# A change to a kernel

A Trainium2 kernel in Tile for eight cores. Each change is traced through the code before it is run; then its result is given, and at the end why.

## The inputs

From the reference program:

~~~python
D_MODEL = 2048
BATCH = 1
SEQ = 256
DEPTH = 1
N_MIXERS = 2
N_A = (DEPTH + N_MIXERS - 1) // N_MIXERS
N_B = DEPTH // N_MIXERS
HEAD_DIM = 64
N_MAPS = D_MODEL // HEAD_DIM
DA_HEADS = N_MAPS // 2
DA_VDIM = 2 * HEAD_DIM
SW_Q_HEADS = N_MAPS
SW_KV_HEADS = 4
SW_WINDOW = 128
BLOCK = 128
NUM_BUCKETS = 32
MAX_DISTANCE = 128
D_FF = 5632
CONV_WIDTH = 3
EPS = 1e-6
kernel_name = "hybrid_diffattn_swa_sink_convffn"
_drawn_inputs = setup_float32
def setup_float32(seed: int = 0) -> dict:
    key = jax.random.key(0)
    ks = jax.random.split(key, 23)
    def nrm(k, shape, scale):
        return jax.random.normal(k, shape, jnp.float32) * scale
    da_w = 2 * DA_HEADS * 2 * HEAD_DIM + DA_HEADS * DA_VDIM
    sw_w = (SW_Q_HEADS + 2 * SW_KV_HEADS) * HEAD_DIM
    return {
        "x": nrm(ks[0], (BATCH, SEQ, D_MODEL), 1.0),
        "rel_table": nrm(ks[1], (NUM_BUCKETS, N_MAPS), 0.5),
        "attn_norm_g": 1.0 + nrm(ks[2], (DEPTH, D_MODEL), 0.02),
        "ffn_norm_g": 1.0 + nrm(ks[3], (DEPTH, D_MODEL), 0.02),
        "da_w_qkv": nrm(ks[4], (N_A, D_MODEL, da_w), D_MODEL ** -0.5),
        "da_w_o": nrm(ks[5], (N_A, DA_HEADS * DA_VDIM, D_MODEL), (DA_HEADS * DA_VDIM) ** -0.5),
        "da_q_gain": 1.0 + nrm(ks[6], (N_A, HEAD_DIM), 0.02),
        "da_k_gain": 1.0 + nrm(ks[7], (N_A, HEAD_DIM), 0.02),
        "da_lam_q1": nrm(ks[8], (N_A, HEAD_DIM), 0.1),
        "da_lam_k1": nrm(ks[9], (N_A, HEAD_DIM), 0.1),
        "da_lam_q2": nrm(ks[10], (N_A, HEAD_DIM), 0.1),
        "da_lam_k2": nrm(ks[11], (N_A, HEAD_DIM), 0.1),
        "da_sub_gain": 1.0 + nrm(ks[12], (N_A, DA_VDIM), 0.02),
        "sw_w_qkv": nrm(ks[13], (N_B, D_MODEL, sw_w), D_MODEL ** -0.5),
        "sw_w_o": nrm(ks[14], (N_B, SW_Q_HEADS * HEAD_DIM, D_MODEL), (SW_Q_HEADS * HEAD_DIM) ** -0.5),
        "sw_q_gain": 1.0 + nrm(ks[15], (N_B, HEAD_DIM), 0.02),
        "sw_k_gain": 1.0 + nrm(ks[16], (N_B, HEAD_DIM), 0.02),
        "sw_sinks": nrm(ks[17], (N_B, SW_Q_HEADS), 1.0),
        "ffn_w_in": nrm(ks[18], (DEPTH, D_MODEL, 2 * D_FF), D_MODEL ** -0.5),
        "ffn_conv_w": nrm(ks[19], (DEPTH, CONV_WIDTH, 2 * D_FF), CONV_WIDTH ** -0.5),
        "ffn_conv_b": nrm(ks[20], (DEPTH, 2 * D_FF), 0.02),
        "ffn_w_out": nrm(ks[21], (DEPTH, D_FF, D_MODEL), D_FF ** -0.5),
    }
def setup_float32(seed=0):
    import zlib
    import numpy as np
    out = dict(_drawn_inputs(seed))
    spreads = {}
    factors = {'ffn_norm_g': 4.816,
     'da_q_gain': 3.904,
     'da_k_gain': 4.201,
     'da_lam_k1': 8.0,
     'da_lam_q2': 8.0,
     'da_sub_gain': 4.448,
     'ffn_conv_b': 4.697}
    for name, (base, spread) in spreads.items():
        noise = np.random.default_rng([zlib.crc32(name.encode()), seed]).standard_normal(out[name].shape)
        drawn = base * np.exp(spread * noise) if base else spread * noise
        out[name] = __import__('jax').numpy.asarray(drawn.astype(out[name].dtype))
    for name, factor in factors.items():
        out[name] = (out[name] * factor).astype(out[name].dtype)
    return out
def setup_inputs():
    return {k: jnp.asarray(v).astype(jnp.bfloat16) for k, v in setup_float32(0).items()}
~~~

## The kernel

This version passes the check below.

~~~python
import numpy as np
import ml_dtypes
import concourse.bass as bass
import concourse.tile as tile
from concourse import mybir
BF = mybir.dt.bfloat16
F32 = mybir.dt.float32
F16 = mybir.dt.float16
ACTF = mybir.ActivationFunctionType
ALU = mybir.AluOpType
AX = mybir.AxisListType
EPS = 1e-6
LAM_INIT = 0.2
GROUPS = [list(range(8))]
OUTSTANDING = 5
def input_shard_spec():
    ax = ("core_a", "core_b", "hbm")
    return {
        "rel_table": (None, ax),
        "ffn_norm_g": (None, ax),
        "da_w_o": (None, None, ax),
        "ffn_w_out": (None, None, ax),
    }
def _onehot_rev():
    d = 255 - np.arange(256)
    df = np.maximum(d, 1).astype(np.float32)
    large = 16 + (np.log(df / np.float32(16)) / np.float32(np.log(8.0)) * np.float32(16)).astype(np.int32)
    b = np.where(d < 16, d, np.minimum(large, 31))
    oh = np.zeros((32, 256), np.float32)
    oh[b, np.arange(256)] = 1.0
    return oh.astype(ml_dtypes.bfloat16)
def kernel(tc, ins, outs):
    nc = tc.nc
    out = outs[0]
    x = ins["x"]
    wqkv = ins["da_w_qkv"]
    w_in = ins["ffn_w_in"]
    act = nc.scalar.activation
    mm = nc.tensor.matmul
    SYNC = mybir.DependencyInfo(mybir.DependencyClass.Sync, mybir.DependencyReason.DATA)
    from contextlib import ExitStack
    with ExitStack() as es:
        sb = es.enter_context(tc.sbuf_pool(name="sb", bufs=1))
        wk2 = es.enter_context(tc.sbuf_pool(name="wk2", bufs=3))
        wp = es.enter_context(tc.sbuf_pool(name="wp", bufs=3))
        psz = es.enter_context(tc.psum_pool(name="psz", bufs=1))
        ps = es.enter_context(tc.psum_pool(name="ps", bufs=7))
        def bank(shape, dtype, name):
            return ps.tile(shape, dtype, name=name, tag="m")
        o_all = [[sb.tile([128, 8, 128], BF, name=f"o_all{t}{h}") for h in range(2)] for t in range(2)]
        h_all = [[sb.tile([128, 8, 128], BF, name=f"h_all{t}{cb}") for cb in range(2)] for t in range(2)]
        ssq_all = [sb.tile([8, 128], F32, name=f"ssq_all{t}") for t in range(2)]
        a_all = [[sb.tile([128, 8, 128], BF, name=f"a_all{j}_{t}") for t in range(2)] for j in range(5)]
        a_half = [sb.tile([128, 4, 128], BF, name=f"a_half_{t}") for t in range(2)]
        FIN = ((0, 0, 256), (1, 0, 192), (1, 192, 256))
        fin = [sb.tile([128, 8, 256], BF, name=f"fin{t}") for t in range(2)]
        landing = [fin[t][:, :, c0:c1] for t, c0, c1 in FIN]
        shared = [*o_all[0], *o_all[1], *h_all[0], *h_all[1], *ssq_all, *[b for a in a_all for b in a], *a_half]
        cc = es.enter_context(
            tc.collective(replica_groups=GROUPS, sems=len(shared) + len(FIN), shared_outs=[t[:] for t in shared] + [t[:] for t in fin])
        )
        sem_of = {id(t): s for t, s in zip(shared, cc.sems)}
        def gather_ap(s, dst, src, pattern="R p f -> S p R f", **kw):
            inc = cc.remote_dma_broadcast_einops(dst, src, remote_sem=s, repeat=pattern, **kw)
            cc.wait_inc(s, inc, acquire=[dst])
        def gather(dst, src, *args, **kw):
            gather_ap(sem_of[id(dst)], dst[:], src, *args, **kw)
        es.enter_context(tc.manual_schedule(engines={mybir.EngineType.PE, mybir.EngineType.SP, mybir.EngineType.Activation, mybir.EngineType.DVE}))
        ones = sb.tile([128, 256], BF, name="ones")
        nc.vector.memset(ones[:], 1.0)
        ident = sb.tile([128, 128], BF, name="ident")
        nc.gpsimd.memset(ident[:], 0.0)
        nc.gpsimd.affine_select(out=ident[:], in_=ident[:], compare_op=ALU.not_equal, fill=1.0, base=0, pattern=[[-1, 128]], channel_multiplier=1)
        anti = sb.tile([128, 128], BF, name="anti")
        nc.gpsimd.memset(anti[:], 0.0)
        nc.gpsimd.affine_select(out=anti[:], in_=anti[:], compare_op=ALU.not_equal, fill=1.0, base=-127, pattern=[[1, 128]], channel_multiplier=1)
        rows1 = sb.tile([32, 128], BF, name="rows1")
        nc.vector.memset(rows1[:], 0.0)
        zt = psz.tile([128, 512], F32, name="zt", tag="z")
        def warm(n, cols=256):
            for _ in range(n):
                mm(zt[:, 0:cols], lhsT=ones[:, 0:128], rhs=ones[:, 0:cols], start=True, stop=True)
        nc.scalar.dma_start(out=rows1[0:16, :], in_=ins["attn_norm_g"][0, :].rearrange("(k p) -> k p", p=128))
        stream = []
        gate = []
        def load(dst, src):
            d = nc.sync.dma_start(out=dst, in_=src)
            if len(stream) >= OUTSTANDING:
                tc.add_manual_dep(d.ins, stream[-OUTSTANDING].ins.name, SYNC, reason="pace the weight stream")
            for g in gate:
                tc.add_manual_dep(d.ins, g.ins.name, SYNC, reason="leave the DMA engines to the exchange")
            stream.append(d)
        x_sb = [sb.tile([128, 2048], BF, name=f"x{t}") for t in range(2)]
        wq_sb, wk_sb, wv_sb = [wp.tile([128, 16, 256], BF, name=n, tag="w") for n in ("wq", "wk", "wv")]
        def load_x(t, hf):
            load(x_sb[t][:, hf * 1024:(hf + 1) * 1024], x[0, t * 128:(t + 1) * 128, hf * 1024:(hf + 1) * 1024])
        load_x(0, 0)
        stream.append(nc.scalar.dma_start(out=x_sb[0][:, 1024:], in_=x[0, 0:128, 1024:]))
        rel_sb = sb.tile([32, 4], BF, name="rel_sb")
        nc.scalar.dma_start(out=rel_sb[:], in_=ins["rel_table"][:, :])
        oh_d = nc.inline_tensor(_onehot_rev(), name="onehot_rev")
        oh = sb.tile([32, 256], BF, name="oh")
        nc.scalar.dma_start(out=oh[:], in_=oh_d[:, :])
        nc.scalar.preload_act_table_set("natural_log_exp_and_others")
        pid = nc.sync.partition_id()
        def load_w(w_sb, base, cs=range(4)):
            for c in cs:
                load(
                    w_sb[:, c * 4:(c + 1) * 4, :],
                    wqkv[0, c * 512:(c + 1) * 512, bass.ds(pid * 256 + base, 256)].rearrange("(k p) n -> p k n", p=128),
                )
        gr_d = nc.dram_tensor("gr_scratch", [4, 384], BF)
        gr_sb = sb.tile([4, 384], BF, name="gr_sb")
        btoe = sb.tile([128, 4, 256], BF, name="btoe")
        xs = sb.tile([128, 2, 256], BF, name="xs")
        winH = sb.tile([128, 16, 128], BF, name="winH")
        wo_sb = sb.tile([128, 16, 256], BF, name="wo")
        wo_v = ins["da_w_o"][0].rearrange("(k p) n -> p k n", p=128)
        winA = sb.tile([128, 16, 512], BF, name="winA")
        winB = sb.tile([128, 16, 896], BF, name="winB")
        w_in_v = w_in[0].rearrange("(k p) n -> p k n", p=128)
        wout_t = [wp.tile([128, 16, 256], BF, name=f"wout{j}", tag="w") for j in range(3)]
        wout_sb = [wout_t[j // 2][:, (j % 2) * 8:(j % 2) * 8 + 8, :] for j in range(5)]
        wouth_sb = wout_t[2][:, 8:12, :]
        w_out_v = ins["ffn_w_out"][0].rearrange("(r c) n -> c r n", c=704)
        def weights():
            for c in range(4):
                yield wo_sb[:, c * 4:(c + 1) * 4, :], wo_v[:, c * 4:(c + 1) * 4, :]
            for w_sb, off, n, width in ((winA, 0, 4, 256), (winB, 256, 2, 448)):
                for k in range(0, 16, n):
                    for g in range(2):
                        yield w_sb[:, k:k + n, g * width:(g + 1) * width], w_in_v[:, k:k + n, bass.ds(pid * 704 + g * 5632 + off, width)]
            for j in range(5):
                for q in range(2):
                    yield wout_sb[j][:, q * 4:(q + 1) * 4], w_out_v[j * 128:(j + 1) * 128, q * 4:(q + 1) * 4]
                    if j < 4:
                        r = j * 2 + q
                        yield wouth_sb[r * 16:(r + 1) * 16], ins["ffn_w_out"][0, r * 704 + 640:(r + 1) * 704].rearrange("(a p) n -> p a n", a=4)
        rest = weights()
        def load_next(n):
            for _, (dst, src) in zip(range(n), rest):
                load(dst, src)
        load_w(wq_sb, 0)
        rows1b = sb.tile([32, 128], BF, name="rows1b")
        nc.gpsimd.memset(rows1b[:], 0.0)
        for k, nm in ((0, "da_q_gain"), (1, "da_k_gain")):
            nc.gpsimd.dma_start(out=rows1b[k:k + 1, :].rearrange("o (t d) -> o t d", t=2), in_=ins[nm][0:1, :].unsqueeze(1).broadcast_to([1, 2, 64]))
        nc.gpsimd.dma_start(out=rows1b[2:3, :], in_=ins["da_sub_gain"][0:1, :])
        nc.gpsimd.dma_start(out=rows1b[3:5, :], in_=ins["ffn_norm_g"][0, :].rearrange("(k p) -> k p", p=128))
        lam_in = sb.tile([1, 4, 64], BF, name="lam_in")
        for k, nm in enumerate(("da_lam_q1", "da_lam_k1", "da_lam_q2", "da_lam_k2")):
            nc.gpsimd.dma_start(out=lam_in[:, k, :], in_=ins[nm][0:1, :])
        gpid = nc.gpsimd.partition_id()
        rows2 = sb.tile([64, 128], BF, name="rows2")
        nc.vector.memset(rows2[:], 0.0)
        cw, cb_ = ins["ffn_conv_w"], ins["ffn_conv_b"]
        for g in range(2):
            for tap in range(3):
                nc.gpsimd.dma_start(out=rows2[g * 20 + tap * 5: g * 20 + tap * 5 + 5, :], in_=cw[0, tap, bass.ds(gpid * 704 + g * 5632, 640)].rearrange("(j c) -> j c", c=128))
            nc.gpsimd.dma_start(out=rows2[g * 20 + 15:g * 20 + 20, :], in_=cb_[0, bass.ds(gpid * 704 + g * 5632, 640)].rearrange("(j c) -> j c", c=128))
            nc.gpsimd.dma_start(out=rows2[40:43, g * 64:(g + 1) * 64], in_=cw[0, :, bass.ds(gpid * 704 + g * 5632 + 640, 64)])
            nc.gpsimd.dma_start(out=rows2[43:44, g * 64:(g + 1) * 64], in_=cb_[0:1, bass.ds(gpid * 704 + g * 5632 + 640, 64)])
        bones = sb.tile([128, 128], BF, name="bones")
        nc.vector.memset(bones[:], 0.0)
        nc.vector.memset(bones[0:64, 0:64], 1.0 / 64)
        nc.vector.memset(bones[64:128, 64:128], 1.0 / 64)
        ones_f = sb.tile([8, 128], F32, name="ones_f")
        nc.vector.memset(ones_f[:], 1.0 / 2048)
        eps_t = sb.tile([128, 2], F32, name="eps_t")
        nc.vector.memset(eps_t[:, 0:1], EPS)
        nc.vector.memset(eps_t[:, 1:2], EPS * EPS)
        ones_v = sb.tile([128, 128], BF, name="ones_v")
        nc.vector.memset(ones_v[:], 1.0 / 128)
        nc.vector.memset(gr_sb[:], -1e30)
        ones_1 = sb.tile([1, 128], F32, name="ones_1")
        nc.vector.memset(ones_1[:], 1.0)
        conv_in = [sb.tile([128, 258], BF, name=f"conv_in{i}") for i in range(11)]
        for t_ in conv_in:
            nc.vector.memset(t_[:, 0:2], 0.0)
        cols1 = sb.tile([128, 32], F32, name="cols1")
        xT = [sb.tile([128, 16, 128], BF, name=f"xT{t}") for t in range(2)]
        scr = sb.tile([128, 1024], BF, name="scr")
        ssq4 = sb.tile([128, 2, 2], F32, name="ssq4")
        msx = sb.tile([128, 2], F32, name="msx")
        rx = sb.tile([128, 2], F32, name="rx")
        emx = sb.tile([128, 2, 128], BF, name="emx")
        def x_tr(t, c):
            pt = bank([128, 4, 128], BF, "pt")
            for k in range(4):
                nc.tensor.transpose(pt[:, k, :], x_sb[t][:, (c * 4 + k) * 128:(c * 4 + k + 1) * 128], ident[:])
            return pt
        def x_ev(t, c, pt, on_act):
            if on_act:
                for k in range(4):
                    act(xT[t][:, c * 4 + k, :], pt[:, k, :], ACTF.Copy, scale=cols1[:, c * 4 + k:c * 4 + k + 1])
            else:
                nc.vector.tensor_tensor(xT[t][:, c * 4:(c + 1) * 4, :], pt[:], cols1[:, c * 4:(c + 1) * 4].unsqueeze(2).broadcast_to([128, 4, 128]), ALU.mult)
        def x_squares(t, hfs=(0, 1)):
            for hf in hfs:
                act(scr[:], x_sb[t][:, hf * 1024:(hf + 1) * 1024], ACTF.Square, accum_out=ssq4[:, hf, t:t + 1])
        scr2 = sb.tile([128, 1024], BF, name="scr2")
        def x_squares_dve(t, hf):
            xs_ = x_sb[t][:, hf * 1024:(hf + 1) * 1024]
            nc.vector.tensor_tensor_reduce(scr2[:], xs_, xs_, 1.0, 0.0, ALU.mult, ALU.add, ssq4[:, hf, t:t + 1])
        def x_stats(t):
            c = slice(t, t + 1)
            nc.vector.tensor_scalar(msx[:, c], ssq4[:, 0, c], ssq4[:, 1, c], 1.0 / 2048, ALU.add, ALU.mult)
            nc.vector.tensor_scalar(emx[:, t, :], ones[:, 0:128], msx[:, c], EPS, ALU.mult, ALU.mult)
        def rsqrt(dst, src, eps=EPS):
            act(dst, src, ACTF.Ln, bias=eps_t[:, 0:1] if eps == EPS else eps_t[:, 1:2])
            act(dst, dst, ACTF.Exp, scale=-0.5)
        def proj(dst, w_sb, t, kts):
            for kt in kts:
                for h in range(2):
                    mm(dst[:, h, :], lhsT=w_sb[:, kt, h * 128:(h + 1) * 128], rhs=xT[t][:, kt, :], start=kt == 0 and h == 0, stop=kt == 15 and h == 1)
        pvv = [None, None]
        def proj_v(t, kts):
            for kt in kts:
                mm(pvv[t][:], lhsT=xT[t][:, kt, :], rhs=wv_sb[:, kt, :], start=kt == 0, stop=kt == 15)
        v_sb = [sb.tile([128, 256], BF, name=f"v_sb{t}") for t in range(2)]
        def v_copy(t):
            nc.vector.tensor_scalar(v_sb[t][:], pvv[t][:], rx[:, t:t + 1], None, ALU.mult)
        class Norm:
            def __init__(self, acc, t, gain, nm):
                self.acc, self.t, self.gain, self.nm = acc, t, gain, nm + str(t)
            def square(self):
                self.sq = sb.tile([128, 2, 128], BF, name="sq" + self.nm)
                act(self.sq[:], self.acc[:], ACTF.Square)
            def var(self):
                self.pv = bank([128, 2, 128], F32, "pv" + self.nm)
                mm(self.pv[:], lhsT=bones[:], rhs=self.sq[:], start=True, stop=False)
                for h in range(2):
                    mm(self.pv[:, h, :], lhsT=emx[:, self.t, :], rhs=ident[:], start=False, stop=h == 1)
            def rstd(self):
                self.rs = sb.tile([128, 2, 128], F32, name="rs" + self.nm)
                rsqrt(self.rs[:], self.pv[:], EPS * EPS)
            def scale(self):
                n_ = sb.tile([128, 2, 128], F16, name="n" + self.nm)
                nc.vector.scalar_tensor_tensor(n_[:], self.acc[:], gains[:, self.gain:self.gain + 1], self.rs[:], ALU.mult, ALU.mult)
                return n_
        qn, kn = [None, None], [None, None]
        sc = [None, None]
        def score_bias(b):
            sc[b] = [bank([128, 2, 128 * (b + 1)], F32, f"s{b}_{m}") for m in range(2)]
            for m in range(2):
                for h in range(2):
                    mm(sc[b][m][:, h, :], lhsT=anti[:], rhs=btoe[:, 2 * h + m, 128 * (1 - b):256], start=h == 0, stop=False)
        def scores(b):
            for h in range(2):
                for kb in range(b + 1):
                    for m in range(2):
                        r = slice(m * 64, m * 64 + 64)
                        mm(sc[b][m][:, h, kb * 128:(kb + 1) * 128], lhsT=qn[b][r, h, :], rhs=kn[kb][r, h, :], start=False, stop=h == 1 and kb == b)
        zsum = [sb.tile([128, 4], F32, name=f"zsum{b}") for b in range(2)]
        nmax = [sb.tile([128, 4], F32, name=f"nmax{b}") for b in range(2)]
        zr = [sb.tile([128, 4], F32, name=f"zr{b}") for b in range(2)]
        pe = [sb.tile([128, 4, 128 * (b + 1)], BF, name=f"pe{b}") for b in range(2)]
        dg = [sb.tile([128, 4, 128], BF, name=f"dg{b}") for b in range(2)]
        def row_max(b, ms=(0, 1)):
            for m in ms:
                nc.vector.tensor_reduce(nmax[b][:, 2 * m:2 * m + 2], sc[b][m][:], axis=AX.X, op=ALU.max, negate=True)
        def exps(b, ms=(0, 1)):
            for m in ms:
                for h in range(2):
                    c = m * 2 + h
                    act(pe[b][:, c, :], sc[b][m][:, h, :], ACTF.Exp, bias=nmax[b][:, c:c + 1], accum_out=zsum[b][:, c:c + 1])
        def diags(b):
            nc.vector.reciprocal(zr[b][:], zsum[b][:])
            for h in range(2):
                act(dg[b][:, h, :], ident[:], ACTF.Copy, scale=zr[b][:, h:h + 1])
                nc.vector.tensor_scalar(dg[b][:, 2 + h, :], ident[:], zr[b][:, 2 + h:3 + h], nlam[:], ALU.mult, ALU.mult)
        po = [None, None]
        aT = [sb.tile([128, 2, b + 1, 128], BF, name=f"aT{b}") for b in range(2)]
        oT = [sb.tile([128, 2, 128], BF, name=f"oT{b}") for b in range(2)]
        ors = [sb.tile([128, 2, 128], F32, name=f"ors{b}") for b in range(2)]
        osq = [sb.tile([128, 2, 128], BF, name=f"osq{b}") for b in range(2)]
        aps = [None, None]
        def combine(b):
            pas = [bank([128, 2 - b, b + 1, 128], F32, f"pa{b}") for _ in range(b + 1)]
            for h in range(2):
                for kb in range(b + 1):
                    for m in range(2):
                        mm(pas[h * b][:, h * (1 - b), kb, :], lhsT=pe[b][:, 2 * m + h, kb * 128:(kb + 1) * 128], rhs=dg[b][:, 2 * m + h, :], start=m == 0, stop=m == 1)
            aps[b] = pas
        def combine_copy(b):
            pas = aps[b]
            if b == 0:
                nc.vector.tensor_copy(aT[0][:], pas[0][:])
            else:
                for h in range(2):
                    nc.vector.tensor_copy(aT[1][:, h:h + 1], pas[h][:])
        def attend(b):
            po[b] = bank([128, 2, 128], F32, f"po{b}")
            for h in range(2):
                for kb in range(b + 1):
                    mm(po[b][:, h, :], lhsT=v_sb[kb][:, h * 128:(h + 1) * 128], rhs=aT[b][:, h, kb, :], start=kb == 0, stop=kb == b)
            act(osq[b][:], po[b][:], ACTF.Square)
        pov_ = [None, None]
        def sub_var(b):
            pov_[b] = bank([128, 2, 128], F32, f"pov{b}")
            mm(pov_[b][:], lhsT=ones_v[:], rhs=osq[b][:], start=True, stop=True)
        def sub_norm(b):
            pov = pov_[b]
            for h in range(2):
                rsqrt(ors[b][:, h, :], pov[:, h, :])
                g = nc.vector.scalar_tensor_tensor(oT[b][:, h, :], po[b][:, h, :], gains[:, 2:3], ors[b][:, h, :], ALU.mult, ALU.mult)
                gather(o_all[b][h], oT[b][:, h, :])
            gate.append(g)
        hT = [sb.tile([128, 2, 128], BF, name=f"hT{t}") for t in range(2)]
        hsq = [sb.tile([128, 2, 128], BF, name=f"hsq{t}") for t in range(2)]
        gains = sb.tile([128, 8], F32, name="gains")
        def o_rhs(t, kt):
            return o_all[t][kt % 2][:, kt // 2, :]
        def h_rhs(t, kt):
            return h_all[t][kt % 2][:, kt // 2, :]
        def out_proj(t, mids=()):
            ph = [bank([128, 128], F32, f"ph{t}{cb}") for cb in range(2)]
            for cb in range(2):
                mm(ph[cb][:], lhsT=xs[:, t, cb * 128:(cb + 1) * 128], rhs=ident[:], start=True, stop=False)
            for i in range(2):
                for cb in range(2):
                    if i * 2 + cb in mids:
                        mids[i * 2 + cb]()
                    for r in range(8):
                        kt = 2 * r + i
                        mm(ph[cb][:], lhsT=wo_sb[:, kt, cb * 128:(cb + 1) * 128], rhs=o_rhs(t, kt), start=False, stop=i == 1 and r == 7)
            hg = sb.tile([128, 2, 128], BF, name=f"hg{t}")
            for cb in range(2):
                g_ = nc.vector.tensor_scalar(hg[:, cb, :], ph[cb][:], gains[:, 3 + cb:4 + cb], None, ALU.mult)
                gather(h_all[t][cb], hg[:, cb, :])
            gate.append(g_)
            phs[t] = ph
        phs = [None, None]
        def out_copies(t):
            ph = phs[t]
            for cb in range(2):
                act(hsq[t][:, cb, :], ph[cb][:], ACTF.Square)
            for cb in range(2):
                act(hT[t][:, cb, :], ph[cb][:], ACTF.Copy)
        def row_sums(t):
            pss = bank([1, 128], F32, f"pss{t}")
            for cb in range(2):
                mm(pss[:], lhsT=ones[:, 0:1], rhs=hsq[t][:, cb, :], start=cb == 0, stop=cb == 1)
            ssq = sb.tile([1, 128], F32, name=f"ssq{t}")
            g_ = nc.vector.tensor_copy(ssq[:], pss[:])
            gather(ssq_all[t], ssq[:], "R p f -> S (R p) f")
            gate.append(g_)
        warm(10)
        p1 = bank([128, 32], BF, "p1")
        nc.tensor.transpose(p1[:], rows1[:], ident[0:32, 0:32])
        nc.vector.tensor_copy(cols1[:], p1[:])
        pts = [x_tr(0, c) for c in range(2)]
        x_ev(0, 0, pts[0], False)
        x_ev(0, 1, pts[1], True)
        load_x(1, 0)
        load_x(1, 1)
        for c in range(2, 4):
            x_ev(0, c, x_tr(0, c), False)
        pr = bank([4, 256], F32, "pr")
        mm(pr[:], lhsT=rel_sb[:], rhs=oh[:], start=True, stop=True)
        nc.vector.tensor_copy(gr_sb[:, 0:256], pr[:])
        load_w(wk_sb, 2048, range(2))
        nc.sync.dma_start(out=gr_d[:, :], in_=gr_sb[:])
        load_w(wk_sb, 2048, range(2, 4))
        base_ap = gr_d[:, :]
        nc.sync.dma_start(out=btoe[:], in_=bass.AP(base_ap.tensor, 0, [[1, 128], [384, 4], [1, 256]]))
        load_w(wv_sb, 4096)
        load(xs[:], x[0, :, bass.ds(pid * 256, 256)].rearrange("(t p) n -> p t n", p=128))
        load_next(9)
        x_squares(0)
        x_stats(0)
        pq0 = bank([128, 2, 128], F32, "pq0")
        proj(pq0, wq_sb, 0, range(16))
        p1b = bank([128, 32], BF, "p1b")
        nc.tensor.transpose(p1b[:], rows1b[:], ident[0:32, 0:32])
        nc.vector.tensor_copy(gains[:, 0:5], p1b[:, 0:5])
        nc.vector.tensor_scalar(gains[:, 0:1], gains[:, 0:1], 0.125, None, ALU.mult)
        nc.vector.tensor_scalar(gains[:, 2:3], gains[:, 2:3], 1.0 - LAM_INIT, None, ALU.mult)
        q0 = Norm(pq0, 0, 0, "q")
        q0.square()
        pts = [x_tr(1, c) for c in range(2)]
        x_ev(1, 0, pts[0], False)
        q0.var()
        x_ev(1, 1, pts[1], False)
        x_squares(1)
        for c in range(2, 4):
            x_ev(1, c, x_tr(1, c), False)
        q0.rstd()
        qn[0] = q0.scale()
        lsum = sb.tile([1, 2], F32, name="lsum")
        lprod = sb.tile([1, 2, 64], F32, name="lprod")
        for k in range(2):
            nc.vector.tensor_tensor(lprod[:, k, :], lam_in[:, 2 * k, :], lam_in[:, 2 * k + 1, :], ALU.mult)
        nc.vector.reduce_sum(lsum[:], lprod[:], axis=AX.X)
        x_stats(1)
        nlam = sb.tile([128, 1], F32, name="nlam")
        pq1 = bank([128, 2, 128], F32, "pq1")
        proj(pq1, wq_sb, 1, range(0, 8))
        pk0 = bank([128, 2, 128], F32, "pk0")
        proj(pk0, wk_sb, 0, range(0, 16))
        act(lsum[:], lsum[:], ACTF.Exp)
        nlam1 = sb.tile([1, 1], F32, name="nlam1")
        nc.vector.tensor_tensor(nlam1[:], lsum[:, 1:2], lsum[:, 0:1], ALU.subtract)
        nc.vector.tensor_scalar(nlam1[:], nlam1[:], -LAM_INIT, None, ALU.add)
        k0 = Norm(pk0, 0, 1, "k")
        k0.square()
        pk1 = bank([128, 2, 128], F32, "pk1")
        proj(pq1, wq_sb, 1, range(8, 12))
        k0.var()
        k0.rstd()
        proj(pq1, wq_sb, 1, range(12, 16))
        q1 = Norm(pq1, 1, 0, "q")
        q1.square()
        proj(pk1, wk_sb, 1, range(0, 4))
        pvv[0] = bank([128, 256], F32, "pvv0")
        proj_v(0, range(0, 4))
        score_bias(0)
        kn[0] = k0.scale()
        scores(0)
        q1.var()
        row_max(0)
        rsqrt(rx[:], msx[:])
        proj_v(0, range(4, 8))
        plam = bank([128, 1], F32, "plam")
        mm(plam[:], lhsT=ones_1[:], rhs=nlam1[:], start=True, stop=True)
        nc.vector.tensor_copy(nlam[:], plam[:])
        exps(0)
        proj(pk1, wk_sb, 1, range(4, 8))
        proj_v(0, range(8, 16))
        diags(0)
        proj(pk1, wk_sb, 1, range(8, 12))
        q1.rstd()
        combine(0)
        proj(pk1, wk_sb, 1, range(12, 16))
        k1 = Norm(pk1, 1, 1, "k")
        k1.square()
        v_copy(0)
        combine_copy(0)
        qn[1] = q1.scale()
        pvv[1] = bank([128, 256], F32, "pvv1")
        attend(0)
        k1.var()
        proj_v(1, range(0, 2))
        sub_var(0)
        score_bias(1)
        proj_v(1, range(2, 16))
        sub_norm(0)
        load_next(4)
        k1.rstd()
        kn[1] = k1.scale()
        scores(1)
        row_max(1)
        exps(1)
        out_proj(0)
        load_next(3)
        diags(1)
        v_copy(1)
        out_copies(0)
        combine(1)
        combine_copy(1)
        row_sums(0)
        p2 = bank([128, 64], BF, "p2")
        nc.tensor.transpose(p2[:], rows2[:], ident[0:64, 0:64])
        cols2 = sb.tile([128, 64], F32, name="cols2")
        nc.vector.tensor_copy(cols2[:], p2[:])
        def norm_1():
            sub_var(1)
            sub_norm(1)
            load_next(4)
        rB = sb.tile([128, 256], F32, name="rB")
        todo = []
        prev = [None, None]
        def flush():
            for b in todo:
                b.s1()
                if prev[0]:
                    prev[0].s2().silu()
                if prev[1]:
                    prev[1].s3()
                prev[0], prev[1] = b, prev[0]
            todo.clear()
        def row_stats(t):
            prs = bank([128, 128], F32, f"prs{t}")
            mm(prs[:], lhsT=ones_f[:], rhs=ssq_all[t][:], start=True, stop=True)
            rsqrt(rB[:, t * 128:(t + 1) * 128], prs[:])
        def up(regions, t, kts, after=()):
            for kt in kts:
                if kt in after:
                    after[kt]()
                for dst, w_sb, col, first, last in regions:
                    mm(dst, lhsT=w_sb[:, kt, col:col + 128], rhs=h_rhs(t, kt), start=first and kt == 0, stop=last and kt == 15)
        COLS = [(winA, 0), (winA, 256), (winA, 128), (winA, 384), (winB, 0), (winB, 448), (winB, 128), (winB, 576), (winB, 256), (winB, 704), (winH, 0)]
        def regions(pu, blocks):
            return [(pu[:, i, :], *COLS[b], i == 0, i == len(blocks) - 1) for i, b in enumerate(blocks)]
        def tap(blk, k):
            if blk == 10:
                return cols2[:, 40 + k:41 + k]
            c = blk % 2 * 20 + k * 5 + blk // 2
            return cols2[:, c:c + 1]
        class Block:
            def __init__(self, j, t, pus):
                self.j, self.t, self.pus = j, t, pus
                self.blks = (10,) if j == 5 else (2 * j, 2 * j + 1)
                self.c = [sb.tile([128, 128], BF, name=f"c{j}_{t}_{i}") for i in range(len(pus))]
                self.lo = 2 + t * 128
            def s1(self):
                lo, t = self.lo, self.t
                for pu, blk, c1 in zip(self.pus, self.blks, self.c):
                    tt = conv_in[blk]
                    nc.vector.tensor_tensor(tt[:, lo:lo + 128], pu, rB[:, t * 128:(t + 1) * 128], ALU.mult)
                    act(c1[:], tt[:, lo:lo + 128], ACTF.Identity, scale=tap(blk, 2), bias=tap(blk, 3))
                return self
            def s2(self):
                for k in (1, 0):
                    for c1, blk in zip(self.c, self.blks):
                        nc.vector.scalar_tensor_tensor(c1[:], conv_in[blk][:, self.lo - 2 + k:self.lo + 126 + k], tap(blk, k), c1[:], ALU.mult, ALU.add)
                return self
            def silu(self):
                n = 64 if self.j == 5 else 128
                if self.j == 5:
                    self.up = wk2.tile([64, 128], BF, name="uph")
                    act(self.up[:], self.c[0][64:128, :], ACTF.Copy)
                else:
                    self.up = self.c[1]
                self.sg = wk2.tile([n, 128], BF, name="sg")
                act(self.sg[:], self.c[0][0:n, :], ACTF.Silu)
                return self
            def s3(self):
                j, t = self.j, self.t
                aj = sb.tile([64 if j == 5 else 128, 128], BF, name=f"aj{j}_{t}")
                nc.vector.tensor_tensor(aj[:], self.sg[:], self.up[:], ALU.mult)
                if j == 5:
                    gather(a_half[t], aj[:], "R (a p) f -> S (R p) a f", sizes={"a": 4})
                else:
                    gather(a_all[j][t], aj[:])
        def ffn_in(t, j, tag):
            n = sum(1 if k == 5 else 2 for k in j)
            pu = bank([128, n, 128], F32, f"pu{tag}{t}")
            blks = [b for k in j for b in ((10,) if k == 5 else (2 * k, 2 * k + 1))]
            it = iter(range(n))
            return regions(pu, blks), [Block(k, t, [pu[:, next(it), :] for _ in range(1 if k == 5 else 2)]) for k in j]
        def out_1():
            out_proj(1)
            load_next(100)
        r, bs = ffn_in(0, (0, 1), "A")
        up(r, 0, (0, 2, 4, 6, 8, 10, 12, 14, 1, 3, 5, 7, 9, 11, 13, 15), {4: lambda: attend(1), 12: norm_1, 1: lambda: row_stats(0)})
        out_proj(1)
        out_copies(1)
        r0, b0 = ffn_in(0, (2, 3), "B")
        r1, b1 = ffn_in(1, (2, 3), "B")
        up(r0, 0, range(0, 6), {3: lambda: row_sums(1)})
        load_next(100)
        for b in bs:
            b.s1()
        for b in bs:
            b.s2()
        r, bs1 = ffn_in(1, (0, 1), "A")
        up(r, 1, range(16), {12: lambda: row_stats(1)})
        up(r0, 0, range(6, 12))
        nc.scalar.preload_act_table(ACTF.Silu)
        for b in bs:
            b.silu().s3()
        todo += bs1
        flush()
        for g in range(2):
            nc.vector.tensor_copy(winH[:, :, g * 64:(g + 1) * 64], winB[:, :, g * 448 + 384:g * 448 + 448])
        up(r1, 1, range(0, 6))
        up(r0, 0, range(12, 16))
        up(r1, 1, range(6, 16))
        todo += b0
        todo += b1[:1]
        for t in range(2):
            for j, tag in ((4, "C"), (5, "H")):
                r, bs = ffn_in(t, (j,), tag)
                up(r, t, range(16))
                todo += bs
            if t == 0:
                todo += b1[1:]
        flush()
        prev[0].s2().silu()
        prev[1].s3()
        prev[0].s3()
        for i, (t, c0, c1) in enumerate(FIN):
            pout = bank([128, c1 - c0], F32, f"pout{i}")
            for cb in range(2):
                lo, hi = max(c0, cb * 128), min(c1, cb * 128 + 128)
                if lo < hi:
                    mm(pout[:, lo - c0:hi - c0], lhsT=hT[t][:, cb, :], rhs=ident[:, lo - cb * 128:hi - cb * 128], start=lo == c0, stop=False)
            for j in range(5):
                for r in range(8):
                    mm(pout[:], lhsT=a_all[j][t][:, r, :], rhs=wout_sb[j][:, r, c0:c1], start=False, stop=False)
            for a in range(4):
                mm(pout[:], lhsT=a_half[t][:, a, :], rhs=wouth_sb[:, a, c0:c1], start=False, stop=a == 3)
            ob = sb.tile([128, c1 - c0], BF, name=f"ob{i}")
            act(ob[:], pout[:], ACTF.Copy)
            gather_ap(cc.sems[len(shared) + i], landing[i], ob[:])
            if i != 1:
                nc.sync.dma_start(out=out[0, t * 128:(t + 1) * 128, :].rearrange("p (r n) -> p r n", r=8), in_=fin[t][:])
~~~

## The check

Each version is built for the chip and then run in the instruction-level simulator with its race detector on. The run must end, and the outputs must be finite and agree with the reference within bounds. A version can fail by a data race, a semaphore race, a deadlock, NaN or inf, wrong values, a read of memory that it has not written, or a refusal by the build. The simulator fills memory that was never written with NaN and refuses most reads of bytes that still belong to an earlier tile. Tile gives a tile its slot at its first write; tiles of one tag take their slots in the order in which the code first writes them, while other ready work may be reordered; a deadlock over slots is found when the kernel is built.

## Change 1, to the kernel above

~~~diff
--- before.py
+++ after.py
@@ -352,21 +352,20 @@
         pts = [x_tr(0, c) for c in range(2)]
         x_ev(0, 0, pts[0], False)
         x_ev(0, 1, pts[1], True)
-        load_x(1, 0)
-        load_x(1, 1)
+        load_w(wk_sb, 2048)
         for c in range(2, 4):
             x_ev(0, c, x_tr(0, c), False)
         pr = bank([4, 256], F32, "pr")
         mm(pr[:], lhsT=rel_sb[:], rhs=oh[:], start=True, stop=True)
         nc.vector.tensor_copy(gr_sb[:, 0:256], pr[:])
-        load_w(wk_sb, 2048, range(2))
         nc.sync.dma_start(out=gr_d[:, :], in_=gr_sb[:])
-        load_w(wk_sb, 2048, range(2, 4))
+        load_x(1, 0)
+        load_x(1, 1)
         base_ap = gr_d[:, :]
         nc.sync.dma_start(out=btoe[:], in_=bass.AP(base_ap.tensor, 0, [[1, 128], [384, 4], [1, 256]]))
         load_w(wv_sb, 4096)
         load(xs[:], x[0, :, bass.ds(pid * 256, 256)].rearrange("(t p) n -> p t n", p=128))
-        load_next(9)
+        load_next(5)
         x_squares(0)
         x_stats(0)
         pq0 = bank([128, 2, 128], F32, "pq0")
@@ -378,13 +377,11 @@
         nc.vector.tensor_scalar(gains[:, 2:3], gains[:, 2:3], 1.0 - LAM_INIT, None, ALU.mult)
         q0 = Norm(pq0, 0, 0, "q")
         q0.square()
-        pts = [x_tr(1, c) for c in range(2)]
-        x_ev(1, 0, pts[0], False)
+        pk0 = bank([128, 2, 128], F32, "pk0")
+        proj(pk0, wk_sb, 0, range(0, 4))
         q0.var()
-        x_ev(1, 1, pts[1], False)
-        x_squares(1)
-        for c in range(2, 4):
-            x_ev(1, c, x_tr(1, c), False)
+        proj(pk0, wk_sb, 0, range(4, 16))
+        rsqrt(rx[:, 0:1], msx[:, 0:1])
         q0.rstd()
         qn[0] = q0.scale()
         lsum = sb.tile([1, 2], F32, name="lsum")
@@ -392,77 +389,82 @@
         for k in range(2):
             nc.vector.tensor_tensor(lprod[:, k, :], lam_in[:, 2 * k, :], lam_in[:, 2 * k + 1, :], ALU.mult)
         nc.vector.reduce_sum(lsum[:], lprod[:], axis=AX.X)
-        x_stats(1)
+        act(lsum[:], lsum[:], ACTF.Exp)
         nlam = sb.tile([128, 1], F32, name="nlam")
-        pq1 = bank([128, 2, 128], F32, "pq1")
-        proj(pq1, wq_sb, 1, range(0, 8))
-        pk0 = bank([128, 2, 128], F32, "pk0")
-        proj(pk0, wk_sb, 0, range(0, 16))
-        act(lsum[:], lsum[:], ACTF.Exp)
         nlam1 = sb.tile([1, 1], F32, name="nlam1")
         nc.vector.tensor_tensor(nlam1[:], lsum[:, 1:2], lsum[:, 0:1], ALU.subtract)
         nc.vector.tensor_scalar(nlam1[:], nlam1[:], -LAM_INIT, None, ALU.add)
         k0 = Norm(pk0, 0, 1, "k")
         k0.square()
-        pk1 = bank([128, 2, 128], F32, "pk1")
-        proj(pq1, wq_sb, 1, range(8, 12))
+        warm(2)
         k0.var()
         k0.rstd()
-        proj(pq1, wq_sb, 1, range(12, 16))
-        q1 = Norm(pq1, 1, 0, "q")
-        q1.square()
-        proj(pk1, wk_sb, 1, range(0, 4))
-        pvv[0] = bank([128, 256], F32, "pvv0")
-        proj_v(0, range(0, 4))
-        score_bias(0)
-        kn[0] = k0.scale()
-        scores(0)
-        q1.var()
-        row_max(0)
-        rsqrt(rx[:], msx[:])
-        proj_v(0, range(4, 8))
         plam = bank([128, 1], F32, "plam")
         mm(plam[:], lhsT=ones_1[:], rhs=nlam1[:], start=True, stop=True)
         nc.vector.tensor_copy(nlam[:], plam[:])
+        pts = [x_tr(1, c) for c in range(2)]
+        x_ev(1, 0, pts[0], False)
+        pts += [x_tr(1, c) for c in range(2, 4)]
+        score_bias(0)
+        kn[0] = k0.scale()
+        x_ev(1, 1, pts[1], True)
+        x_ev(1, 2, pts[2], False)
+        scores(0)
+        pq1 = bank([128, 2, 128], F32, "pq1")
+        proj(pq1, wq_sb, 1, range(0, 8))
+        row_max(0)
+        x_ev(1, 3, pts[3], False)
         exps(0)
-        proj(pk1, wk_sb, 1, range(4, 8))
-        proj_v(0, range(8, 16))
+        pvv[0] = bank([128, 256], F32, "pvv0")
+        proj_v(0, range(0, 8))
+        proj(pq1, wq_sb, 1, range(8, 12))
+        proj_v(0, range(8, 12))
         diags(0)
-        proj(pk1, wk_sb, 1, range(8, 12))
-        q1.rstd()
+        proj(pq1, wq_sb, 1, range(12, 13))
         combine(0)
-        proj(pk1, wk_sb, 1, range(12, 16))
+        proj_v(0, range(12, 16))
+        combine_copy(0)
+        v_copy(0)
+        x_squares(1, (0,))
+        proj(pq1, wq_sb, 1, range(13, 16))
+        attend(0)
+        x_squares_dve(1, 1)
+        q1 = Norm(pq1, 1, 0, "q")
+        q1.square()
+        pk1 = bank([128, 2, 128], F32, "pk1")
+        proj(pk1, wk_sb, 1, range(0, 4))
+        sub_var(0)
+        proj(pk1, wk_sb, 1, range(4, 16))
+        sub_norm(0)
+        load_next(3)
+        x_stats(1)
         k1 = Norm(pk1, 1, 1, "k")
         k1.square()
-        v_copy(0)
-        combine_copy(0)
+        pvv[1] = bank([128, 256], F32, "pvv1")
+        proj_v(1, range(0, 2))
+        q1.var()
+        k1.var()
+        k1.rstd()
+        q1.rstd()
+        rsqrt(rx[:, 1:2], msx[:, 1:2])
+        kn[1] = k1.scale()
         qn[1] = q1.scale()
-        pvv[1] = bank([128, 256], F32, "pvv1")
-        attend(0)
-        k1.var()
-        proj_v(1, range(0, 2))
-        sub_var(0)
         score_bias(1)
-        proj_v(1, range(2, 16))
-        sub_norm(0)
-        load_next(4)
-        k1.rstd()
-        kn[1] = k1.scale()
-        scores(1)
-        row_max(1)
-        exps(1)
-        out_proj(0)
-        load_next(3)
-        diags(1)
-        v_copy(1)
-        out_copies(0)
-        combine(1)
-        combine_copy(1)
-        row_sums(0)
         p2 = bank([128, 64], BF, "p2")
         nc.tensor.transpose(p2[:], rows2[:], ident[0:64, 0:64])
         cols2 = sb.tile([128, 64], F32, name="cols2")
         nc.vector.tensor_copy(cols2[:], p2[:])
+        proj_v(1, range(2, 8))
+        out_proj(0, {2: lambda: scores(1)})
+        load_next(4)
+        row_max(1)
+        exps(1)
+        proj_v(1, range(8, 16))
+        v_copy(1)
+        diags(1)
+        out_copies(0)
+        combine(1)
+        combine_copy(1)
         def norm_1():
             sub_var(1)
             sub_norm(1)
@@ -543,7 +545,7 @@
             out_proj(1)
             load_next(100)
         r, bs = ffn_in(0, (0, 1), "A")
-        up(r, 0, (0, 2, 4, 6, 8, 10, 12, 14, 1, 3, 5, 7, 9, 11, 13, 15), {4: lambda: attend(1), 12: norm_1, 1: lambda: row_stats(0)})
+        up(r, 0, (0, 2, 4, 6, 1, 3, 5, *range(7, 16)), {4: lambda: attend(1), 1: norm_1, 3: lambda: row_sums(0), 15: lambda: row_stats(0)})
         out_proj(1)
         out_copies(1)
         r0, b0 = ffn_in(0, (2, 3), "B")
~~~

### Trace

**Step 1. The diff, hunk by hunk.**
- Hunk 1: `load_w(wk_sb, 2048)` moves ahead of the two `load_x(1, ...)` loads, which now follow the `gr_d` store. `load_next(9)` becomes `load_next(5)`. Touches tag "w", `x_sb[1]`, and the `rest` generator.
- Hunk 2: `pk0` is projected around `q0.var()`. The x transposes of t=1 leave this place. `rsqrt(rx[:, 0:1], msx[:, 0:1])` is new.
- Hunk 3: the section from lambda to `cols2` is reordered. New calls include `warm(2)`, `x_squares(1, (0,))`, `x_squares_dve(1, 1)`, `out_proj(0, {2: lambda: scores(1)})` and `rsqrt(rx[:, 1:2], msx[:, 1:2])`. `load_next(4)` and `load_next(3)` become `load_next(3)` and `load_next(4)`. `row_sums(0)` leaves. Touches PSUM tag "m" (7 slots), `ssq4`, `scr`, `scr2`, `rx`.
- Hunk 4: the k-tile order of the first `up` changes, and `norm_1`, `row_sums(0)` and `row_stats(0)` are hooked at k-tiles 1, 3 and 15.

**Step 2. Tag "w" and the x loads.** First writes are `wq`, `wk`, `wv`, in the same order as before. Does moving `x_sb[1]` put a read before its load? The first reader is `x_tr(1, c)` in hunk 3, after `load_x(1, 0)` and `load_x(1, 1)`. `btoe` is still loaded after the `gr_d` store and before `score_bias(0)`. Nothing is misplaced here.

**Step 3. PSUM slots.** Could a first write wait for a bank that is freed only later in the code? Live banks in code order:
- `pq0`, `p1b` (freed by the copy to `gains`), `pk0`, `pvq0`: three live after `q0.var()`. `q0.scale()` leaves `pk0`.
- `pvk0` and `plam` come and go. Four `pt` tiles are made, one of them freed by `x_ev(1, 0, ...)` before the last two. `pk0` plus three `pt` makes four, and `score_bias(0)` makes six.
- `k0.scale()`, `x_ev(1, 1)` and `x_ev(1, 2)` leave three; `pq1` makes four. `exps(0)` and `x_ev(1, 3)` leave `pq1`.
- `pvv0` and `pa0` make three, then both are freed. `po0`, `pk1` and `pov0` make four. `sub_norm(0)` leaves two.
- `pvv1` and two variance banks make five. After the scales only `pvv1` remains.
- Two score banks, `p2` (freed) and two `ph` banks make five. `exps(1)`, `v_copy(1)` and `out_copies(0)` empty them; `combine(1)` takes two.

The peak is six of seven, and every freeing reader stands before the write that could need its bank.

**Step 4. Statistics.** Is `rx` written before each use? `v_copy(0)` reads column 0, written by the new `rsqrt` after `x_stats(0)`. `v_copy(1)` reads column 1, written by `rsqrt(rx[:, 1:2], msx[:, 1:2])` after `x_stats(1)`. `q1.var()` reads `emx[:, 1, :]`, also after `x_stats(1)`. Both halves of `ssq4` for t=1 are produced first: half 0 by ScalarE `Square` with an accumulator, half 1 by `tensor_tensor_reduce` on VectorE. The latter reads one SBUF tensor twice, starting in the same quadrant, so the Trainium skill's VectorE warning about inputs in different quadrants is not met. Its accumulator is F32. The Trainium skill does not say how the builder treats this call, so a small doubt stays.

**Step 5. Attention operands.** `diags(0)` reads `nlam`, copied from `plam` earlier. `attend(0)` reads `v_sb[0]` and `aT[0]`, written by `v_copy(0)` and `combine_copy(0)` just above. `scores(1)` runs at `i * 2 + cb == 2`, after both scales and `score_bias(1)`. Its banks differ from the open `ph` groups, so on the Trainium skill's PSUM page its matmuls clear no bits of those groups; they also use `start=False`.

**Step 6. The first `up`.** The order is 0, 2, 4, 6, 1, 3, 5, 7 ... 15. Start falls at kt 0, first region only, and stop at kt 15, which comes last. `row_sums(0)` at kt 3 reads `hsq[0]`, written by `out_copies(0)`. `row_stats(0)` at kt 15 follows the gather into `ssq_all[0]`. The order holds.

**Step 7. The weight stream, counted.** `weights()` yields 4 pieces of `wo`. `winA` has n = 4, so k = 0, 4, 8, 12 with two g each gives 8 pieces (numbers 5 to 12). `winB` has n = 2, so k = 0, 2, ..., 14 with two g each gives 16 pieces (13 to 28). `zip(range(n), rest)` draws from `range` first, so no piece is lost between calls.

Calls in the new code, in order:
- `load_next(5)`: pieces 1 to 5, all of `wo` and `winA` k=0 g=0.
- `load_next(3)` after `sub_norm(0)`: 6 to 8, `winA` up to k=4 g=1.
- `load_next(4)` after `out_proj(0, ...)`: 9 to 12, the rest of `winA`.
- `load_next(4)` in `norm_1`: 13 to 16.
- `load_next(100)`: everything from 17 on.

`out_proj(0)` needs all of `wo`, which is present. The first `up` reads `winA` for k-tiles 0 to 15, which are present.

**Step 8. Who writes `winB` before its first reader?** Pieces 13 to 16 are k=0 g=0, k=0 g=1, k=2 g=0, k=2 g=1. They cover `winB[:, 0:4, :]`, k-tiles 0 to 3.

The next lines are unchanged: `r0, b0 = ffn_in(0, (2, 3), "B")`, then `up(r0, 0, range(0, 6), {3: lambda: row_sums(1)})`, then `load_next(100)`. Blocks 4 to 7 map to `(winB, 0)`, `(winB, 448)`, `(winB, 128)` and `(winB, 576)`. By hand:
- kt 0: `winB[:, 0, 0:128]` and three more slices, loaded.
- kt 3: `winB[:, 3, ...]`, the last loaded k-tile.
- kt 4: `winB[:, 4, 0:128]` belongs to piece 17, which `load_next(100)` issues only below this `up`.
- kt 5: also piece 17 or 18.

Could another line write `winB` earlier? The name is otherwise used only in `COLS` and as the source of the `winH` copy. `out_1`, which also holds a `load_next(100)`, is never called; the code calls `out_proj(1)` directly. So nothing does.

The same count on the passing code is 9 + 4 + 3 + 4 = 20. That loads pieces 13 to 20, k-tiles 0 to 7, and covers `range(0, 6)`. The new sum, 5 + 3 + 4 + 4 = 16, is four pieces short.

**Step 9. What the early read does.** Dependencies are taken from code order. The matmul at kt 4 precedes the DMA, so it gets no wait on it; the DMA instead waits for the matmul's read. PE and SP are under `manual_schedule`, so the written order stands. `winB` is a single-use tile in `sb` with no earlier contents at those columns, so the stationary operand is memory never written.

**Step 10. Remaining places.** `load_next(100)` first writes the `wout` tiles after every reader of `wq`, `wk` and `wv`. The gates on those loads are DVE instructions that stand earlier. No cycle follows from either.

**Step 11. Weighing.** The read of `winB` k-tiles 4 and 5 before their load is certain on every schedule. Nothing found earlier in the code is more than a doubt; the one such item is the builder's acceptance of `tensor_tensor_reduce`. The NaN would follow from the unwritten read, so the read itself is met first. The forecast is a failure by a read of memory never written, at `up(r0, 0, range(0, 6), ...)`.

Verdict before the run: it reads memory that it has not written, or goes out of bounds (chance of passing: 4 in 100).

### Result

The version read memory that it had not written, or went out of bounds.

~~~text
concourse.bass_interp.WorkerFailure: Worker process crashed during simulation: 1 (exit code 1), 2 (exit code 1), 3 (exit code 1), 4 (exit code 1), 6 (exit code 1), 7 (exit code 1), 8 (exit code 1)
Worker 1 raised RuntimeError: Attempt to read data for sbuf tensor winB_174 (id: 47) accessed memory that's uninitialized
(The other workers' errors are in this exception's `raised`, and on stderr.)
~~~

## Trying a fix

Steps 8 and 9 already found this fault: the uninitialized sbuf tensor winB_174 is `winB`, read at k-tiles 4 and 5 by `up(r0, 0, range(0, 6), ...)` with only 16 pieces issued. Four more pieces are owed before it; `norm_1` is the latest existing place.

~~~diff
--- before.py
+++ after.py
@@ -469,5 +469,5 @@
             sub_var(1)
             sub_norm(1)
-            load_next(4)
+            load_next(8)
         rB = sb.tile([128, 256], F32, name="rB")
         todo = []
~~~

The calls now sum to 5 + 3 + 4 + 8 = 20 pieces, so `winB` k-tiles 0 to 7 are issued before the first reader of k-tiles 0 to 5; `load_next(100)` supplies the rest before `range(6, 12)`. The moved loads write fresh columns of `winB`, take no slot and wait only on earlier gates, so no cycle arises. What remains is a fault behind the crash, such as a wrong value from the reordered statistics. Chance of passing: 90 in 100.

The patched version passed the check.

The run confirms the count: 20 pieces now precede the first reader of `winB`. It is a cure, though the patched version was not run on a chip. It gives up issuing pieces 17 to 20 only below that `up`; the call after `out_proj(0, ...)` could have been raised instead. "Four more pieces are owed" is false: 17 and 18 suffice. "wait only on earlier gates" is too: `load` also paces each on the load `OUTSTANDING` places earlier.

## Why change 1 failed

A read depends only on writes that stand before it in the code, so the draws from `rest` must cover each reader's k-tiles by then. K-tiles 4 and 5 are pieces 17 and 18. Before the change, 9 + 4 + 3 + 4 = 20 pieces protected these unchanged lines.

A chip would be harmed too (not run): by the code's order the matmuls multiply whatever SBUF holds there, and the weights land later.

The trace in hindsight. Steps 7 and 8 decided it and hold, by numbering the pieces and summing the draws. "Four pieces short" in step 8 holds as a comparison with the passing kernel, but the reader itself lacks only two. Step 4 left a doubt over the builder's acceptance of `tensor_tensor_reduce`; the patched version keeps that call, so the check accepts it. The bank order of step 3 and the k-tile order of step 6 also stand unchanged in the patched version. No second fault showed.

To carry over. When a change alters the counts given to a shared load generator such as `load_next`, number its pieces and sum the draws before each reader. Compare the result with the k-tiles which that reader uses, even if the reader's own lines are unchanged.
